# A change to a kernel

A Trainium2 kernel in raw Bass. Each change is traced through the code before it is run; then its result is given, and at the end why.

## The inputs

From the reference program:

~~~python
D_MODEL = 1024
BATCH = 1
SEQ = 2048
DEPTH = 1
DEC_BATCH = 8
DEC_SEQ = 8
PAST_LEN = 4096
PAGE_SIZE = 128
N_MIXERS = 4
W_GRP = D_MODEL // N_MIXERS
D_IN = 9 * W_GRP
LRU_HEADS = 4
LRU_HD = W_GRP // LRU_HEADS
LRU_CONV = 4
LRU_C = 8.0
SCONV_W = 3
S5_CH = 16
S5_GROUPS = W_GRP // S5_CH
S5_STATE = 64
ATT_HEADS = 4
HEAD_DIM = W_GRP // ATT_HEADS
PATTERNS = ((128, 1), (512, 4), (2048, 16))
MAX_WINDOW = 2048
Q_BLK = 128
REL_BUCKETS = 32
REL_MAX_DIST = 2048
N_GROUPS = 4
EXP_PER_GROUP = 8
N_EXPERTS = N_GROUPS * EXP_PER_GROUP
TOP_K = 2
D_EXPERT = 512
MOE_BLK = 128
EPS = 1e-6
NEG = -1e30
kernel_name = 'hybrid_parallel_groups_decode_step'
~~~

The reference program's inputs, by name, type and shape:

~~~text
x_prompt: float32 [1, 2048, 1024]
x_sample: float32 [8, 8, 1024]
c_prompt: float32 [1, 1024]
c_sample: float32 [8, 1024]
state_lru_h: float32 [1, 8, 256]
state_lru_conv: float32 [1, 8, 3, 256]
state_sconv: float32 [1, 8, 2, 256]
state_s5_re: float32 [1, 8, 16, 64]
state_s5_im: float32 [1, 8, 16, 64]
cache_win_k: float32 [1, 8, 2048, 4, 64]
cache_win_v: float32 [1, 8, 2048, 4, 64]
rel_bias: float32 [32, 4]
mod_w: float32 [1, 1024, 6144]
mod_b: float32 [1, 6144]
norm_mix: float32 [1, 1024]
norm_ffn: float32 [1, 1024]
w_in: float32 [1, 1024, 2304]
lru_conv_w: float32 [1, 4, 256]
lru_conv_b: float32 [1, 256]
lru_wa: float32 [1, 4, 64, 64]
lru_ba: float32 [1, 256]
lru_wx: float32 [1, 4, 64, 64]
lru_bx: float32 [1, 256]
lru_lambda: float32 [1, 256]
sconv_w: float32 [1, 3, 256]
s5_log_dt: float32 [1, 16]
s5_a_re: float32 [1, 16, 64]
s5_a_im: float32 [1, 16, 64]
s5_b_re: float32 [1, 16, 64, 16]
s5_b_im: float32 [1, 16, 64, 16]
s5_c_re: float32 [1, 16, 16, 64]
s5_c_im: float32 [1, 16, 16, 64]
s5_d: float32 [1, 256]
s5_glu_w: float32 [1, 256, 512]
s5_glu_b: float32 [1, 512]
q_norm: float32 [1, 64]
k_norm: float32 [1, 64]
out_norm: float32 [1, 1024]
w_out: float32 [1, 1024, 1024]
router_g_w: float32 [1, 1024, 4]
router_g_b: float32 [1, 4]
router_e_w: float32 [1, 1024, 32]
router_e_b: float32 [1, 32]
moe_w_gate: float32 [1, 32, 1024, 512]
moe_w_up: float32 [1, 32, 1024, 512]
moe_w_down: float32 [1, 32, 512, 1024]
~~~

## The kernel

This version passes the check below. Parts that the changes do not touch are left out, as marked.

~~~python
from contextlib import ExitStack
import numpy as np
import concourse.bass as bass
from concourse import mybir
F32 = mybir.dt.float32
I32 = mybir.dt.int32
ALU = mybir.AluOpType
ACT = mybir.ActivationFunctionType
AX = mybir.AxisListType
P = 128
D = 1024
KT = D // P
TP = 2048
NB, NS = 8, 8
T = TP + NB * NS
W = 256
NT = -(-T // P)
# ... lines 18 to 21 left out
NCP = TP // CL
NC = NCP + NB
GH = 8
# ... lines 25 to 44 left out
HB = 64
RUNB = T // 128 + 1
NBLK = 32 * RUNB + 1
LOW, HIGH = slice(0, HB), slice(HB, P)
assert NPAIR >= (2 * T + NE * (MOEB - 1)) // MOEB
DE = 512
FIRST = ["c_silu", "glu_done", "glu_gelu", "glu_y", "h_ready", "hs_ready", "ld_modw0", "ld_modw1",
# ... lines 52 to 55 left out
         "qk_ready", "qk_sq", "qk_sqrt", "qk_ss", "qkT_ready", "v_free", "v_mm", "s5_ang", "s5_et", "s5_ff", "s5_fin", "s5_g",
         "s5_h", "s5_kern", "s5_step", "s5_trig", "s5_y", "z_free", "z_mm", "norm1_ss", "hd_ready", "mod_out", "mod_turned", "rows_zero",
# ... lines 58 to 68 stand in the diff
    for step in schedule:
        base[step] = n
        n += tiles.get(step[0], 0)
    return base
def build(nc, A, O):
    with ExitStack() as ctx:
        sems = {}
        def S(name):
            name = AGAIN.get(name, name)
            if name not in sems:
                sems[name] = ctx.enter_context(nc.semaphore(name))
            return sems[name]
        def linker(eng, name):
            count = [0]
            def link(ins):
                count[0] += 1
                ins.then_inc(S(name), 1)
                eng.wait_ge(S(name), count[0])
            return link
        arena = ctx.enter_context(nc.sbuf_tensor("arena", [P, 53200], F32))
        top = [0]
        def take(n, at=None):
            if at is None:
                at = top[0]
                top[0] += n
            assert at + n <= 53200, (at, n)
            return arena[:, at:at + n]
        bank = [ctx.enter_context(nc.psum_tensor(f"bank{i}", [P, 512], F32)) for i in range(8)]
        ident = take(P)
# ... lines 98 to 109 left out
        s5_at = top[0]
# ... lines 111 to 125 left out
        h_at = top[0]
        hT = take(KT * T).rearrange("p (k t) -> p k t", k=KT)
        w_at = top[0]
# ... lines 129 to 147 left out
        top[0] = s5_at + 3072
        grow = take(3072).rearrange("p (n d) -> p n d", n=3)
        ts = take(2056, s5_at + 3072)
        mw = take(48).rearrange("p (n h) -> p n h", n=12)
        hsel = take(4)
        so = take(64)
        sst = take(4)
        assert top[0] <= h_at
        top[0] = h_at
        ssb = take(2048).rearrange("p (n k) -> p n k", n=4)
# ... lines 158 to 164 stand in the diff
        vc_at = top[0]
        xt = take(2 * 1024).rearrange("p (n d) -> p n d", n=2)
        x1 = take(2 * 1024).rearrange("p (n d) -> p n d", n=2)
# ... lines 168 to 171 left out
        spp = take(1288, vc_at + 5632)
        sov = take(256, vc_at + 6920)
        spt = take(11 * P).rearrange("p (n m) -> p n m", n=11)
        shift_s = take(1024, top[0] - 11 * P)
# ... lines 176 to 182 stand in the diff
        v1 = take(4096).rearrange("p (b c) -> p b c", b=16)
        v2 = take(4096).rearrange("p (b c) -> p b c", b=16)
# ... lines 185 to 197 stand in the diff
        rk = take(2 * P).rearrange("p (n i e) -> p n i e", n=2, i=4)
        gx, one4, pen = (take(16).rearrange("p (i e) -> p i e", i=4) for _ in range(3))
        m1, mn, dif, gp, p1 = (take(4) for _ in range(5))
        m2 = take(4)
        cnt, cbase, nblk, ends, starts, ones32, le, ohu, tu = (take(32) for _ in range(9))
        pay = take(NT * 8).bitcast(I32).rearrange("p (i k w) -> p i k w", i=NT, k=2)
        payf = take(NT * 8, top[0] - NT * 8).rearrange("p (i k w) -> p i k w", i=NT, k=2)
        slot = take(24).rearrange("p (n i k) -> p n i k", n=3, k=2)
        rowi = take(NT * 2).bitcast(I32).rearrange("p (i k) -> p i k", k=2)
        nP = take(1)
# ... lines 208 to 214 stand in the diff
        assert kc_at + 3 * 4096 <= vc_at + 4096
        yb = take(2 * 1024, vc_at + 6144).rearrange("p (s d) -> p s d", s=2)
        g2p = take(1024, vc_at + 8192)
        fac = take(1024, vc_at + 9216)
        assert vc_at + 8192 + 2048 <= m_at
        top[0] = s5_at
# ... lines 221 to 243 left out
        eps_c = sm[:, 399:400]
# ... lines 245 to 248 left out
        def dram(name, shape, dt=F32):
            return nc.dram_tensor(name, shape, dt).ap()
        mod_d = dram("mod_d", (9, 6144))
        z_d = dram("z_d", (12, P, T))
        y5_d = dram("y5_d", (2, P, T))
        mix_d = dram("mix_d", (6, P, T))
        qkT_d = dram("qkT_d", (4, P, T))
        tab_d = dram("tab_d", (4, L1 + L2 + L3))
        sk1_d = dram("sk1_d", (4, P, L1))
        sk2_d = dram("sk2_d", (4, P, L2))
# ... lines 259 to 264 stand in the diff
        def zc(i, *cs):
# ... lines 266 to 268 left out
        SCHEDULE = [("mod",), ("norm1",), *(("z", i, c) for c in range(3) for i in range(2)), ("modp", 0),
# ... lines 270 to 275 left out
                    ("gluo",), ("sqC",), *tile(0), *tile(1), ("tab",), ("outC",), ("Ac", 0), *tile(2), ("outCn",), ("A", 0), ("Aw", 0), ("Ac", 1),
# ... lines 277 to 283 stand in the diff
                k0 = max(n - 1, 0)
                BLOCKS.append((0, c, slice(n * QB, (n + 1) * QB), slice(k0 * QB, (n + 1) * QB), range(k0, n + 1)))
            for r in range(4):
# ... lines 287 to 295 stand in the diff
            if u in (28, 56):
                out.append(("so", u // 28 - 1))
            hf, n = divmod(u, 28)
            if hf < 2:
                for f, first in (("sS", 3), ("sV", 18)):
                    for p in range(2):
                        if 0 <= n - first - 6 * p < 3:
                            out.append((f, 2 * hf + p, n - first - 6 * p))
                if n == 13:
                    out += [("sB", hf), ("sE", hf)]
                if 15 <= n < 18:
                    out.append(("sT", hf, n - 15))
# ... lines 308 to 321 stand in the diff
            if (i, j) == (-1, 5):
                out.append(("grow", 1))
            if (i, j) == (0, 0):
# ... lines 325 to 331 stand in the diff
        ROUTE = {}
        for b, i in ((0, 8), (1, 10), (2, 13), (3, 17)):
            for j, names in ((2, RSTEPS[:1]), (4, RSTEPS[1:2]), (6, RSTEPS[2:4])):
                ROUTE.setdefault((i, j), []).extend((f, b) for f in names)
# ... lines 336 to 345 stand in the diff
            return range(4 * b, min(4 * b + 4, NT))
        ZN = {s[1:]: n for n, s in enumerate(s for s in SCHEDULE if s[0] == "z")}
        TILES = {"A": 10, "s5prep": 4, "s5a": 4, "s5b": 5, "s5c": 8, "outA": 5, "outB": 5, "outC": 5, "glu": 10, "qkt": 1, "tab": 7}
        base = ring_plan(SCHEDULE, TILES)
        RB = 4
        def mx(n):
# ... lines 352 to 369 left out
        def barrier(eng):
# ... lines 371 to 379 left out
                    eng.sem_inc(S("second_part"), 1)
# ... lines 381 to 386 stand in the diff
        def merged(i):
            return i + 1 - (i > OWN)
        def row_count(i):
            return T - TP if i == OWN else P
# ... lines 391 to 411 left out
        def _(sp):
            def mod(step):
# ... lines 414 to 417 left out
                def part(c):
                    t0, w = CHUNKS[c]
                    sp.dma_start(hT[:, :, t0:t0 + w], A["xT"][:, :, t0:t0 + w]).then_inc(S(f"ld_x{c}"), 16)
# ... lines 421 to 484 left out
            def bar(step, n):
# ... lines 486 to 514 left out
            def ldq(step, c):
# ... lines 516 to 518 left out
                sp.wait_ge(S("st_qkT"), 16 * min(4 * c + 4, NT))
# ... lines 520 to 526 left out
            def att_out(step, u):
# ... lines 528 to 533 left out
            def smp_out(step, hf):
                sp.wait_ge(S("smp_o"), hf + 1)
# ... lines 536 to 541 stand in the diff
                    for q in range(2):
                        sp.wait_ge(S(f"st_att{q}"), 64 * (t0 // 512 + 1))
                    sp.dma_start(ma[:, i % 2].rearrange("p q h c -> p q (h c)"),
                                 att_d[:, t0:t0 + P].rearrange("q t c -> t q c")).then_inc(S(f"ld_ma{i % 2}"), 16)
                else:
                    sp.wait_ge(S("st_smp"), 32)
# ... lines 548 to 565 stand in the diff
            def grows(step, own):
                if own:
                    sp.wait_ge(S("smp_o"), 2)
                    for rows_to, c in ((x1[0:64, OWN], 2), (h2[0:64, OWN], 4), (shift_s[0:64], 3)):
                        sample_rows(rows_to, c, "ld_rows_s")
            def row_out(step, i):
                r, t0 = row_count(i), row_at(i)
# ... lines 573 to 581 stand in the diff
                    sp.dma_start(w[s].rearrange("p k n -> p (k n)"), A[name][e]).then_inc(S(f"ld_{name}{s}"), 16)
            def pre(step):
                sp.wait_ge(S("att_s"), NU)
                sp.wait_ge(S("att_pv"), NU)
                weights_of(0, None)
            def stored(step):
                for q in range(2):
                    sp.wait_ge(S(f"st_x1{q}"), 16 * (9 - q))
                    sp.wait_ge(S(f"st_h2{q}"), 16 * (9 - q))
# ... lines 591 to 608 stand in the diff
            link = linker(pool, "pool_own")
            link(pool.memset(ones, 1.0))
            link(pool.memset(eps_c, EPS))
# ... lines 612 to 620 left out
            def load_xa(j):
                xa = ztile(XA, j)
                pool.dma_start(buf[5][:, 3:3 + TP], xa[:, 0:TP]).then_inc(S("ld_lru"), 16)
                pool.dma_start(buf[5][:, 3 + TP:3 + TP + 88].rearrange("p (b s) -> p b s", b=NB)[:, :, 3:11],
                               xa[:, TP:T].rearrange("p (b s) -> p b s", b=NB)).then_inc(S("ld_lru"), 16)
# ... lines 626 to 631 left out
            def conv(step, j):
                rows, st = slice(j * P, j * P + P), stage_a(j)
# ... lines 634 to 644 left out
            def scan(step, j):
                rows, st = slice(j * P, j * P + P), stage_a(j)
# ... lines 647 to 653 left out
            def sconv(step, j):
                rows, st = slice(j * P, j * P + P), stage_b(j)
# ... lines 656 to 699 left out
            def out(step):
                row = {"outAn": 0, "outBn": 2, "outCn": 4}[step[0]]
                pool.wait_ge(S("out_normed"), OUTN[step[0][:-1]])
                for j in range(2):
                    pool.dma_start(mix_d[row + j], buf[OUTS[step[0][3]][j]][:, 0:T]).then_inc(S("st_mixd"), 16)
            def bar(step, n):
# ... lines 706 to 709 left out
            def smp(step):
# ... lines 711 to 715 left out
                pool.dma_start(hsel, A["hsel"]).then_inc(S("ld_ts"), 16)
                def keys(b):
                    if b >= 2:
                        pool.wait_ge(S("smp_s"), b - 1)
                    pool.dma_start(kc[:, b % 2], A["kc"][b]).then_inc(S(f"ld_kc{b % 2}"), 16)
                def values(b):
                    if b >= 2:
                        pool.wait_ge(S("smp_pv"), b - 1)
                    pool.dma_start(vc[:, b % 2], A["vc"][b]).then_inc(S(f"ld_vc{b % 2}"), 16)
                    pool.dma_start(vn[0:8, b % 2], O["v"][TP + 8 * b:TP + 8 * b + 8]).then_inc(S(f"ld_vc{b % 2}"), 16)
                for f, b in ((keys, 0), (keys, 1), (values, 0), (values, 1), (keys, 2), (keys, 3), (keys, 4), (keys, 5), (values, 2), (values, 3),
                             (values, 4), (values, 5), (keys, 6), (keys, 7)):
# ... lines 728 to 743 stand in the diff
                pool.dma_start(tok_v[:, NBLK - 1:NBLK, :], dflt[:, 0:1, :]).then_inc(S("st_dflt"), 16)
# ... lines 745 to 756 left out
            def scatter(step, b):
                if b == 0:
                    pool.wait_ge(S("st_dflt"), 32)
                pool.wait_ge(S("pay_ready"), b + 1)
                pool.wait_ge(S("dest_ready"), b + 1)
                for i in batch(b):
                    r = row_count(i)
                    for k in range(2):
                        pool.indirect_dma_start(out=tok_d, out_offset=bass.IndirectOffsetOnAxis(ap=rowi[0:r, i, k:k + 1], axis=0),
                                                in_=pay[0:r, i, k], in_offset=None).then_inc(S("st_tok"), 16)
            def moe(step):
# ... lines 768 to 772 left out
                    pool.tensor_copy(tokc[:, s:s + 1].unsqueeze(1), toks[:, bass.ds(b, 1), 0:1]).then_inc(S("tok_copied"), 1)
# ... lines 774 to 777 left out
                def factors(n, s):
                    b = entry(pool, blk, n, 0, NBLK - 1)
                    pool.tensor_copy(cur[:, s:s + 1], toks[:, bass.ds(b, 1), 2:4]).then_inc(S("cur_copied"), 1)
                def add(n, s):
# ... lines 782 to 785 left out
                    pool.tensor_copy(sidx[:, s:s + 1].unsqueeze(1), toks[:, bass.ds(b, 1), 1:2]).then_inc(S("sid_copied"), 1)
                    pool.wait_ge(S("sid_copied"), n + 1)
# ... lines 788 to 790 left out
                    pool.wait_ge(S("yH"), n + 1)
# ... lines 792 to 794 left out
                def body(it):
                    last = isinstance(it, int) and it == LAST
                    for s in range(2):
                        n = it * 2 + s
                        if not last:
                            gather(n + 4, s)
# ... lines 801 to 806 stand in the diff
                pool.wait_ge(S("route_done"), 1)
# ... lines 808 to 823 left out
                pool.dma_start(O["y"][TP:T], grow_s[0:64, 2]).then_inc(S("st_fin"), 16)
# ... lines 825 to 828 left out
        def _(act):
# ... lines 830 to 833 left out
                act.sem_inc(S("c_silu"), 1)
# ... lines 835 to 845 left out
            def norm1(step):
# ... lines 847 to 854 left out
                def rstd(*cs):
# ... lines 856 to 862 left out
                def affine(c):
# ... lines 864 to 866 left out
                    for k in range(AFK):
                        link(act.activation(hT[:, k, t0:t0 + w], hT[:, k, t0:t0 + w], ACT.Identity,
                                            bias=modT[:, k, 0:1], scale=1.0))
# ... lines 870 to 993 left out
            def bar(step, n):
# ... lines 995 to 1007 left out
            def att_exp(step, u):
                w = 128 * len(BLOCKS[u // 4][4])
                act.wait_ge(S("att_max"), u + 1)
                link(act.activation(ssb[:, u % 4, 0:w], ssb[:, u % 4, 0:w], ACT.Exp, bias=ost[:, (u // 4) % 2, u % 4, 64:65], scale=-1.0,
                                    accum_out=ost[:, (u // 4) % 2, u % 4, 65:66]))
                act.sem_inc(S("att_exp"), 1)
            def att_turned(step, u):
                if u % 2:
                    w = 128 * len(BLOCKS[u // 4][4])
# ... lines 1017 to 1023 stand in the diff
                link(act.activation(spp, sss, ACT.Exp, bias=sst[:, 1:2], accum_out=sst[:, 2:3]))
# ... lines 1025 to 1032 left out
            def mrg_exp(step, i):
                if i != OWN:
                    act.wait_ge(S("mrg_d"), merged(i))
                    link(act.activation(mw[:, 4:6], mw[:, 2:4], ACT.Exp))
# ... lines 1037 to 1045 stand in the diff
                act.wait_ge(S("b7_full"), B7[step] + 1)
                if i >= 2:
                    act.wait_ge(S("prj_mm"), 2 * (i - 1))
# ... lines 1049 to 1051 left out
                act.sem_inc(S("odT_ready"), 1)
            def x1_squares(step, i):
                r = row_count(i)
                act.wait_ge(S("x1_ready"), i + 1)
# ... lines 1056 to 1068 left out
            def logits(step, i):
# ... lines 1070 to 1079 left out
            def ranks(step, b):
# ... lines 1081 to 1088 left out
            def moe(step):
# ... lines 1090 to 1141 left out
        def _(dve):
            link = linker(dve, "dve_own")
            TT, STT, TS = dve.tensor_tensor, dve.scalar_tensor_tensor, dve.tensor_scalar
# ... lines 1145 to 1462 left out
                dve.sem_inc(S("glu_y"), 1)
# ... lines 1464 to 1499 left out
            def att_max(step, u):
# ... lines 1501 to 1507 left out
                if u >= 4:
                    dve.wait_ge(S("att_pT"), u - 3)
                dve.wait_ge(S("att_s"), u + 1)
                m = ost[:, (u // 4) % 2, u % 4, 64:65]
                link(dve.tensor_tensor_reduce(out=ssb[:, u % 4, 0:w], in0=bank[u % 2][:, 0:w], in1=tab[:, tab.shape[1] - w:],
                                              scale=-1.0, scalar=3e38, op0=ALU.add, op1=ALU.min, accum_out=m))
                dve.sem_inc(S("att_max"), 1)
            def att_turned(step, u):
                if u % 2 == 0:
                    w = 128 * len(BLOCKS[u // 4][4])
# ... lines 1518 to 1525 stand in the diff
                    dve.wait_ge(S("att_pv"), u + 1)
                    link(dve.tensor_copy(ost[:, bk % 2, :, 0:64], bank[4][:, 0:256].rearrange("p (h c) -> p h c", h=4)))
                    dve.sem_inc(S("att_o"), 1)
            def smp(step):
# ... lines 1530 to 1536 left out
                dve.sem_inc(S("qb_ready"), 1)
# ... lines 1538 to 1552 left out
            def smp_out(step, hf):
# ... lines 1554 to 1561 left out
                dve.sem_inc(S("smp_o"), 1)
            def grows(step, own):
                if own:
                    dve.wait_ge(S("ld_rows_s"), 16 * 3)
# ... lines 1566 to 1571 stand in the diff
                    return
                dve.wait_ge(S(f"ld_ma{i % 2}"), 16 * (i // 2 + (i % 2 == 0)))
                m = ma[:, i % 2]
# ... lines 1575 to 1579 left out
            def mrg_sum(step, i):
                r = row_count(i)
                o = od[0:r, i % 2]
                if i >= 2:
                    dve.wait_ge(S("b7_full"), B7["mo", i - 2] + 1)
                if i != OWN:
                    m = ma[:, i % 2]
                    e1, e2, den, w1, w2 = (mw[:, n] for n in (4, 5, 6, 7, 8))
                    dve.wait_ge(S("mrg_e"), merged(i))
# ... lines 1589 to 1596 left out
                    link(TT(osq.rearrange("p (h c) -> p h c", h=4), m[:, 1, :, 0:64], bc(w2, 64), ALU.mult))
# ... lines 1598 to 1612 stand in the diff
                if q == 0 and i >= 2:
# ... lines 1614 to 1627 stand in the diff
                ss = mw[0:r, 11, 0:1]
# ... lines 1629 to 1640 left out
            def route_group(step, b):
# ... lines 1642 to 1660 left out
            def route_first(step, b):
# ... lines 1662 to 1664 left out
            def route_second(step, b):
# ... lines 1666 to 1685 left out
                dve.sem_inc(S("pay_ready"), 1)
# ... lines 1687 to 1729 left out
                dve.sem_inc(S("ut_ready"), 1)
# ... lines 1731 to 1742 left out
            def moe(step):
# ... lines 1744 to 1794 left out
            run({"modp": modp, "s5par": s5par, "norm1": norm1, "Ac": conv, "Ap": lru, "As": scan, "B": sconv, "s5tab": s5tab,
# ... lines 1796 to 1802 stand in the diff
            mm = pe.matmul
# ... lines 1804 to 1962 left out
            def tab(step):
                pe.wait_ge(S("ld_tab"), 32)
                for c in range(7):
# ... lines 1966 to 1968 left out
                    mm(mx(n)[0:4, 0:w], rbx[0:33], tabc[0:33, 512 * c:512 * c + w], start=True, stop=True).then_inc(S("mx_full"), 1)
            def att_scores(step, u):
# ... lines 1971 to 1977 left out
                mm(bank[u % 2][:, 0:128 * len(vt)], qkT[rr, h // 2, q], qkT[rr, 2 + h // 2, k], start=True, stop=True).then_inc(S("att_s"), 1)
            def att_turn(step, u):
                vt = BLOCKS[u // 4][4]
# ... lines 1981 to 1988 stand in the diff
                h, bk = u % 4, u // 4
                v = v2 if ps else v1
                pe.wait_ge(S("att_ptA" if u % 2 else "att_ptV"), u // 2 + 1)
# ... lines 1992 to 1996 left out
                ins.then_inc(S("att_pv"), 1)
            def smp_scores(step, pair, c):
                hf, p = divmod(pair, 2)
                two = [(b, slice(32 * (b % 4), 32 * (b % 4) + 32)) for b in (2 * pair, 2 * pair + 1)]
                if c == 0:
                    for b, rr in two:
                        pe.wait_ge(S(f"ld_kc{b % 2}"), 16 * (b // 2 + 1))
                    pe.wait_ge(S("qb_ready"), 1)
                if hf and p == 0:
                    pe.wait_ge(S("smp_pt"), 3)
                    if c == 2:
                        pe.wait_ge(S("smp_o"), 1)
# ... lines 2009 to 2041 left out
            def mrg_turn(step, i):
                r = row_count(i)
                pe.wait_ge(S("mrg_o"), i + 1)
                if B7[step]:
                    pe.wait_ge(S("b7_free"), B7[step])
                else:
                    pe.wait_ge(S("smp_o"), 2)
# ... lines 2049 to 2070 stand in the diff
                pe.wait_ge(S("b7_free"), B7[step])
# ... lines 2072 to 2075 left out
            def logits(step, i):
# ... lines 2077 to 2081 left out
                mm(bank[7][0:r, 0:36], ones[0:1, 0:r], rb[0:1, :], start=False, stop=True).then_inc(S("b7_full"), 1)
            def ranks(step, b):
# ... lines 2084 to 2089 left out
                mm(bank[7][:, P:P + 32 * n], ones, mf, start=True, stop=True).then_inc(S("b7_full"), 1)
            def units(step):
                pe.wait_ge(S("ut_ready"), 1)
                pe.wait_ge(S("prj_free"), 2 * NT)
                pe.transpose(bank[6][0:8, 0:P], q8, ident).then_inc(S("ut_mm"), 1)
            def moe(step):
# ... lines 2096 to 2123 left out
                def up(n, s, w, full):
# ... lines 2125 to 2137 left out
                    for k in range(KT):
                        gate = mm(bank[2][HIGH, :], xgT[:, s, k, LOW], wg[w][:, k, :], start=(k == 0), stop=(k == KT - 1), tile_position=(0, HB))
# ... lines 2140 to 2180 left out
                                             ("y_mm", it * 2 + 1, 2)])
# ... lines 2182 to 2188 stand in the diff
    large = 16 + (np.log(nf / 16) / np.log(2048 / 16) * 16).astype(np.int32)
# ... lines 2190 to 2200 left out
        add = np.where(n > 0, np.log(np.maximum(n, 1)), NEG)
        out.append(np.concatenate([oh, add[None]], axis=0))
# ... lines 2203 to 2210 left out
def layout(i):
# ... lines 2212 to 2222 left out
    half = lambda v: np.asarray(v)[0].reshape(2, P).T
# ... lines 2224 to 2241 left out
    st = lambda v: np.concatenate([v[0].T, v[0].T], axis=0)
# ... lines 2243 to 2272 left out
    A = {n: nc.dram_tensor(n, a.shape, mybir.dt.from_np(a.dtype), kind="ExternalInput").ap() for n, a in arrays.items()}
# ... lines 2274 to 2288 left out
~~~

## The check

Each version is built for the chip and then run in the instruction-level simulator with its race detector on. The run must end, and the outputs must be finite and agree with the reference within bounds. A version can fail by a data race, a semaphore race, a deadlock, NaN or inf, wrong values, a read of memory that it has not written, or a refusal by the build. The simulator fills memory that was never written with NaN and refuses most reads of bytes that still belong to an earlier tile.

## Change 1, to the kernel above

~~~diff
--- before.py
+++ after.py
@@ -58,11 +58,13 @@
          "ld_gb", "tab_done"]
 SECOND = ["att_exp", "att_max", "att_o", "att_pT", "att_ptA", "att_ptV", "att_pv", "att_s", "dest_ready", "g_mm",
           "b7_full", "b7_free", "h2T_ready", "h2_ready", "h2_stored", "hT_mm", "hT_ready", "h_ready2", "mrg_d",
-          "mrg_e", "mrg_o", "mrg_rstd", "mrg_ss", "odT_ready", "prj_free", "prj_mm", "qb_ready",
+          "mrg_e", "mrg_o", "mrg_rstd", "odT_ready", "prj_free", "prj_mm", "qb_ready",
           "route_const", "route_done", "rt_e", "rt_mm", "rt_oh", "silu", "smp_exp", "smp_max", "smp_o", "smp_pT",
           "smp_pt", "smp_pv", "smp_s", "u_mm", "x1_ready", "x1_rstd", "xT_mm", "xtA", "xtV",
           "yA", "yV", "y_mm",
-          "yH", "tok_copied", "cur_copied", "sid_copied", "pay_ready", "ut_ready", "ut_mm"]
+          "yH", "tok_copied", "cur_copied", "sid_copied", "pay_ready", "ut_ready", "ut_mm",
+          "w_mm", "w_free", "w_out", "w_scaled", "w2_ready", "ld_ww", "ld_wx0", "ld_wx1", "ld_wx2", "ld_wx3",
+          "st_wx0", "st_wx1", "st_wx2", "st_wx3"]
 AGAIN = dict(zip(SECOND, FIRST))
 def ring_plan(schedule, tiles):
     base, n = {}, 0
@@ -158,7 +160,9 @@
         pt = take(2048).rearrange("p (n k) -> p n k", n=4)
         ost = take(2 * 264).rearrange("p (n h c) -> p n h c", n=2, h=4)
         kc_at = top[0]
-        wo = take(8192).rearrange("p (k n) -> p k n", k=KT)
+        top[0] += 8192
+        w2 = take(2048, kc_at).rearrange("p (k n) -> p k n", k=2)
+        w2g = take(2048, kc_at + 2048).rearrange("p (k n) -> p k n", k=2)
         kc = take(2 * 2560, kc_at).rearrange("p (n h k) -> p n h k", n=2, h=2)
         sss = take(1288, kc_at + 5120)
         qb = take(512, kc_at + 6408).rearrange("p (b n m) -> p b n m", b=NB, n=2)
@@ -176,7 +180,9 @@
         rw = take(288).rearrange("p (k n) -> p k n", k=KT)
         rb = take(36)
         osq = take(256)
+        nrow_at = top[0]
         nrow = take(1024)
+        WB = [take(512, at) for at in (kc_at + 6920, kc_at + 7432, vc_at + 7176, nrow_at, nrow_at + 512, s5_at + 5128)]
         assert top[0] <= m_at
         top[0] = m_at
         qkT = take(4 * T).rearrange("p (n t) -> p n t", n=4)
@@ -185,13 +191,14 @@
         grow_s = take(3072, m_at).rearrange("p (n d) -> p n d", n=3)
         mixl = take(2 * 768).rearrange("p (n k t) -> p n k t", n=2, k=6)
         ma = take(2 * 528).rearrange("p (n q h c) -> p n q h c", n=2, q=2, h=4)
+        xw = take(4 * 512, top[0] - 2 * 528).rearrange("p (n c) -> p n c", n=4)
+        junk = mixl[:, 0, 0:2].rearrange("p k t -> p (k t)")
         od = take(2 * 256).rearrange("p (n c) -> p n c", n=2)
         odt = take(2 * 256).rearrange("p (n k t) -> p n k t", n=2, k=2)
         assert top[0] <= 53200
-        rt_at = h_at + 4 * NBLK
         toks = take(4 * NBLK, h_at).bitcast(I32).rearrange("p (b w) -> p b w", w=4)
-        dflt = take(4 * (NBLK - 1), h_at).bitcast(I32).rearrange("p (b w) -> p b w", w=4)
-        top[0] = rt_at
+        top[0] = kc_at + 4096
+        dflt = take(4 * (NBLK - 1)).bitcast(I32).rearrange("p (b w) -> p b w", w=4)
         tri = take(P)
         io32 = take(32)
         oh1, oh2, em, tt, R = (take(P).rearrange("p (i e) -> p i e", i=4) for _ in range(5))
@@ -208,7 +215,7 @@
         cols = take(16)
         q8 = take(8)
         io_i = take(33).bitcast(I32)
-        assert top[0] <= kc_at
+        assert top[0] <= vc_at
         w0 = [take(4096, m_at + 3072 + 4096 * n) for n in range(3)]
         w1 = [take(4096, kc_at + 4096 * n) for n in range(3)]
         wg, wu, wd = ([w[n].rearrange("p (k n) -> p k n", k=k) for w in (w0, w1)] for n, k in ((0, KT), (1, KT), (2, 4)))
@@ -259,6 +266,7 @@
         sk3_d = dram("sk3_d", (4, NS, L3))
         att_d = dram("att_d", (2, TP, 264))
         smp_d = dram("smp_d", (NB, 4, NS, 64))
+        xp_d = dram("xp_d", (T, D))
         h2_d = dram("h2_d", (T, D))
         tok_d = dram("tok_d", (P * NBLK, 4), I32)
         tok_v = tok_d.rearrange("(p b) w -> p b w", p=P)
@@ -277,7 +285,9 @@
                     *tile(3), ("tabs", 0), ("Ap", 0), ("As", 0), *tile(4), *tile(5), ("A", 1), ("Aw", 1), *tile(6), ("tabs", 1), ("Ap", 1), ("As", 1), *tile(7),
                     ("sqA",), ("B", 0), *tile(8), ("outA",), ("outAn",), *tile(9), ("tabs", 2), ("B", 1), *tile(10), ("sqB",), *tile(11), ("outB",),
                     ("outBn",), *tile(12), *tile(13), ("ldq", 0), *tile(14), ("ldq", 1), *tile(15), ("ldq", 2), *tile(16), *tile(17), *tile(18),
-                    ("ldq", 3), ("ldq", 4), ("bar", 1), ("smp",)]
+                    ("ldq", 3), ("ldq", 4), ("bar", 1), ("smp",), ("ww", 0), ("wl", 0), ("wi", 0), ("wi", 1), ("wi", 2), ("wi", 3), ("wl", 1)]
+        WFIRST = 2
+        ONEBANK = 80
         BLOCKS = []
         for c in range(4):
             for n in range(4 * c, 4 * c + 4):
@@ -287,9 +297,35 @@
                 BLOCKS.append((1, c, slice(r + 4 * QB * c, r + 4 * (QB * (c + 1) - 1) + 1, 4),
                                slice(r, r + 4 * (QB * (c + 1) - 1) + 1, 4), range(4 * r, 4 * r + c + 1)))
         NU = 4 * len(BLOCKS)
+        NW = 2 * NT
+        WAT = [WFIRST + 40 * q + (2 * p + 2 if p else 0) for q in range(2) for p in range(NT)]
+        WITEMS = []
+        for n in range(NW):
+            WITEMS += [("x", n)] + ([("gate", n), ("g1", n)] if n % NT == 0 else [])
+        XI = {n: m for m, (f, n) in enumerate(WITEMS) if f == "x"}
+        def w_at(n):
+            return TP if n % NT == 0 else P * (n % NT - 1)
+        def w_rows(n):
+            return T - TP if n % NT == 0 else P
+        def later(u):
+            out = [("we", n) for n in range(NW) if WAT[n] + 2 == u]
+            return out + [("wsc", n // NT) for f, n in out if n % NT == 0]
+        def partial(u):
+            out = []
+            for n in range(NW):
+                if u in (WAT[n], WAT[n] + 1):
+                    out.append(("w", n, u - WAT[n]))
+                if u == WAT[n] and n + 1 < NW and n:
+                    out.append(("wl", n + 1))
+                if u == WAT[n] + 3:
+                    out.append(("wst", n))
+                    out += [("wi", m) for m in range(4, len(WITEMS)) if XI[n] <= m - 4 and (n + 1 == NW or m - 4 < XI[n + 1])]
+                if n == NT - 1 and u == WAT[n] + 2:
+                    out.append(("ww", 1))
+            return out
         def unit(u):
-            pair = [("au", u), ("au", u + 1)] if u % 2 == 0 else []
-            return [(f, n) for f, n in [("ao", u - 3), *pair, ("at", u - 1), ("ap", u - 2)] if 0 <= n < NU]
+            pair = [("au", u), *((f, n) for f, n in later(u)), ("au", u + 1)] if u % 2 == 0 else []
+            return [(f, n) for f, n in [("ao", u - 3), *pair, ("at", u - 1), ("ap", u - 2)] if f in ("we", "wsc") or 0 <= n < NU]
         VPART = ((0, 4), (4, 8), (8, 11))
         def sample(u):
             out = []
@@ -308,14 +344,14 @@
             return out
         def tiles(i, j):
             out = [[("pe", i - 1, 1), ("x", i - 1), ("m1", i + 1)],
-                   [("m2", i + 1), ("l", i - 2), ("mx", i + 1), ("xt", i)],
-                   [("m3", i + 1)],
+                   [("m2", i + 1), ("l", i - 2), ("xt", i)],
+                   [],
                    [("n3", i - 1)],
                    [("pe", i, 0), ("ma", i + 2), ("st", i - 1)],
                    [("mo", i + 1)],
                    [("t", i - 1, 0)],
                    [("t", i - 1, 1)]][j]
-            out = [("p", i, j // 4, j % 4)] + out
+            out = ([("p", i, j // 4)] if j % 4 == 3 else []) + out
             out = [s for s in out if 0 <= s[1] < NT]
             if (i, j) == (-1, 4):
                 out.append(("growv", 0))
@@ -325,7 +361,7 @@
                 out.append(("growv", 1))
             if (i, j) == (7, 0):
                 out.append(("rinit",))
-            if (i, j) == (9, 5):
+            if (i, j) == (12, 1):
                 out.append(("pre",))
             return out + ROUTE.get((i, j), [])
         RSTEPS = ["r0", "r1", "r2", "re", "rk", "r3", "r4", "sc"]
@@ -336,10 +372,14 @@
             for j, names in ((0, RSTEPS[4:6]), (2, RSTEPS[6:])):
                 ROUTE.setdefault((i + (b < 3), j if b < 3 else 7), []).extend((f, b) for f in names)
         ROUTE.setdefault((NT + 1, 2), []).extend([("w1",)] + [(f, 4) for f in RSTEPS] + [("ut",)])
-        FIRST_ROW = 48
-        for u in range(FIRST_ROW + 8 * (NT + 4)):
-            i, j = divmod(u - FIRST_ROW, 8)
-            SCHEDULE += unit(u) + sample(u) + (tiles(i - 2, j) if i >= 0 else [])
+        FIRST_ROW = max(WAT) + 2
+        BOTH = NU + 3 - FIRST_ROW
+        for u in range(NU + 3 + 8 * (NT + 4) - 2 * BOTH):
+            SCHEDULE += unit(u) + sample(u) + partial(u)
+            n = u - FIRST_ROW
+            for g in (2 * n, 2 * n + 1) if n < BOTH else (n + BOTH,):
+                if g >= 0:
+                    SCHEDULE += tiles(g // 8 - 2, g % 8)
         B7 = {s: n for n, s in enumerate(s for s in SCHEDULE if s[0] in ("mo", "t", "l", "rk"))}
         SCHEDULE += [("moe",)]
         def batch(b):
@@ -381,6 +421,9 @@
             return f
         def rows(i):
             return min(P, T - i * P)
+        def turned(u):
+            w = 128 * len(BLOCKS[u // 4][4])
+            return bank[2][:, 256 * (u % 2):256 * (u % 2) + w] if u < ONEBANK else bank[2 + u % 2][:, 0:w]
         OWN = 1
         def row_at(i):
             return TP if i == OWN else P * (i - (i > OWN))
@@ -536,6 +579,8 @@
                 sp.dma_start(smp_d[4 * hf:4 * hf + 4].rearrange("b h s c -> (b h s) c"), so).then_inc(S("st_smp"), 16)
             def row_att(step, i):
                 t0 = row_at(i)
+                if i == 0:
+                    parts_stored()
                 if i >= 2:
                     sp.wait_ge(S("mrg_o"), i - 1)
                 if i != OWN:
@@ -548,18 +593,48 @@
                     for b in range(NB):
                         sp.dma_start(od[8 * b:8 * b + 8, i % 2].rearrange("p (h c) -> p h c", h=4),
                                      smp_d[b].rearrange("h s c -> s h c")).then_inc(S("ld_od"), 16)
-            def row_in(step, i):
-                r, t0 = row_count(i), row_at(i)
-                if i >= 2:
-                    sp.wait_ge(S("prj_mm"), 2 * (i - 1))
-                sp.dma_start(mixl[:, i % 2, :, 0:r], mix_d[:, :, t0:t0 + r].rearrange("k p t -> p k t")).then_inc(S(f"ld_mix{i % 2}"), 16)
+            def part_mix(step, n):
+                r, t0 = w_rows(n), w_at(n)
+                if n >= 2:
+                    sp.wait_ge(S("w_mm"), n - 1)
+                sp.dma_start(mixl[:, n % 2, :, 0:r], mix_d[:, :, t0:t0 + r].rearrange("k p t -> p k t")).then_inc(S(f"ld_mix{n % 2}"), 16)
+            def part_weights(step, q):
+                if q:
+                    sp.wait_ge(S("w_mm"), NT)
+                for k in range(6):
+                    sp.dma_start(WB[k], A["w_out"][:, k, 512 * q:512 * q + 512]).then_inc(S("ld_ww"), 16)
+            def part_row(step, m):
+                f, n = WITEMS[m]
+                c = slice(512 * (n // NT), 512 * (n // NT) + 512)
+                if m >= 4:
+                    f4, n4 = WITEMS[m - 4]
+                    if f4 == "x":
+                        sp.wait_ge(S(f"st_wx{m % 4}"), 16 * sum(1 for e in range(m % 4, m - 3, 4) if WITEMS[e][0] == "x"))
+                    elif f4 == "gate":
+                        sp.wait_ge(S("w_out"), n4 + 1)
+                    else:
+                        sp.wait_ge(S("w_scaled"), 6 * (n4 // NT) + 6)
+                done = S(f"ld_wx{m % 4}")
+                if f == "x":
+                    sp.dma_start(xw[0:w_rows(n), m % 4], A["x"][w_at(n):w_at(n) + w_rows(n), c]).then_inc(done, 16)
+                elif f == "gate":
+                    sp.dma_start(xw[0:64, m % 4], mod_d[1:9, 2 * D + c.start:2 * D + c.stop].unsqueeze(1).broadcast_to([NB, NS, 512])).then_inc(done, 16)
+                else:
+                    sp.dma_start(xw[:, m % 4], mod_d[0:1, 2 * D + c.start:2 * D + c.stop].broadcast_to([P, 512])).then_inc(done, 16)
+            def part_out(step, n):
+                r, t0, m = w_rows(n), w_at(n), XI[n]
+                sp.wait_ge(S("w_out"), n + 1)
+                sp.dma_start(xp_d[t0:t0 + r, 512 * (n // NT):512 * (n // NT) + 512], xw[0:r, m % 4]).then_inc(S(f"st_wx{m % 4}"), 16)
+            def parts_stored():
+                for s in range(4):
+                    sp.wait_ge(S(f"st_wx{s}"), 16 * sum(1 for m in XI.values() if m % 4 == s))
             def row_x(step, i):
                 r, t0 = row_count(i), row_at(i)
                 if i < 2:
                     sp.wait_ge(S("smp_o"), 2)
                 else:
                     sp.wait_ge(S("x1_ready"), i - 1)
-                sp.dma_start(xt[0:r, i % 2], A["x"][t0:t0 + r]).then_inc(S(f"ld_xt{i % 2}"), 16)
+                sp.dma_start(xt[0:r, i % 2], xp_d[t0:t0 + r]).then_inc(S(f"ld_xt{i % 2}"), 16)
             def sample_rows(out, c, done):
                 rows_of = mod_d[1:9, c * D:(c + 1) * D]
                 sp.dma_start(out, rows_of.unsqueeze(1).broadcast_to([NB, NS, D])).then_inc(S(done), 16)
@@ -573,9 +648,11 @@
                 sp.wait_ge(S("h2_ready"), i + 1)
                 sp.dma_start(O["y"][t0:t0 + r], x1[0:r, i % 2]).then_inc(S(f"st_x1{i % 2}"), 16)
                 sp.dma_start(h2_d[t0:t0 + r], h2[0:r, i % 2]).then_inc(S(f"st_h2{i % 2}"), 16)
-            def weights_of(e, free):
+            def weights_of(e, free, names=("wg", "wu", "wd")):
                 s = e % 2
                 for name, used_by, w in (("wg", "g_mm", wg), ("wu", "u_mm", wu), ("wd", "y_mm", wd)):
+                    if name not in names:
+                        continue
                     if e >= 2:
                         sp.wait_ge(S(f"ld_{name}{s}"), 16 * (e // 2))
                         sp.wait_ge(S(used_by), free)
@@ -591,18 +668,20 @@
                 sp.sem_inc(S("h2_stored"), 1)
                 sp.dma_start(g2p, mod_d[0:1, 5 * D:6 * D].broadcast_to([P, D])).then_inc(S("ld_g2"), 16)
                 sp.wait_ge(S("b7_free"), B7["l", NT - 1] + 1)
-                weights_of(1, None)
+                weights_of(1, None, ("wg", "wd"))
                 sp.dma_start(grow_s[0:64, 0], O["y"][TP:T]).then_inc(S("ld_fin"), 16)
                 sample_rows(grow_s[0:64, 1], 5, "ld_fin")
             def moe(step):
                 sp.wait_ge(S("route_done"), 1)
+                sp.wait_ge(S("st_tok"), 16 * 2 * NT)
+                weights_of(1, None, ("wu",))
                 for e in range(2, NE):
                     weights_of(e, entry(sp, wfree, e - 2, 1, NPAIR + 1))
                 for name in ("wg", "wu", "wd"):
                     for s in range(2):
                         sp.wait_ge(S(f"ld_{name}{s}"), 16 * NE // 2)
             run({"mod": mod, "modp": modp, "z": z, "wq": wq, "qkv": qkv, "qkt": qkt, "tabl": tabl, "tabs": tab, "ldq": ldq, "bar": bar,
-                 "ao": att_out, "so": smp_out, "ma": row_att, "mx": row_in, "xt": row_x, "st": row_out, "grow": grows,
+                 "ao": att_out, "so": smp_out, "ma": row_att, "ww": part_weights, "wl": part_mix, "wi": part_row, "wst": part_out, "xt": row_x, "st": row_out, "grow": grows,
                  "pre": pre, "w1": stored, "moe": moe})
         @block.gpsimd
         def _(pool):
@@ -728,16 +807,15 @@
                     f(b)
                 pool.dma_start(rw, A["rw"]).then_inc(S("ld_wo"), 16)
                 pool.dma_start(rb[0:1], A["rb"]).then_inc(S("ld_wo"), 16)
-                pool.dma_start(nrow, A["nffn"].broadcast_to([P, D])).then_inc(S("ld_rows"), 16)
                 values(6)
                 values(7)
                 pool.wait_ge(S("smp_exp"), 2)
-                pool.dma_start(wo, A["w_out"]).then_inc(S("ld_wo"), 16)
+                pool.dma_start(w2, A["w_out"][:, 6:8]).then_inc(S("ld_wo"), 16)
+                pool.wait_ge(S("w_mm"), NW)
+                pool.dma_start(nrow, A["nffn"].broadcast_to([P, D])).then_inc(S("ld_rows"), 16)
                 for q, c in enumerate((2, 4, 3)):
                     pool.dma_start(grow[:, q], mod_d[0:1, c * D:(c + 1) * D].broadcast_to([P, D])).then_inc(S("ld_rows"), 16)
             def rinit(step):
-                pool.wait_ge(S("att_pT"), NU)
-                pool.wait_ge(S("att_pv"), NU)
                 link(pool.memset(dflt, 0))
                 link(pool.iota(dflt[:, :, 1], pattern=[[0, NBLK - 1]], base=T, channel_multiplier=1))
                 pool.dma_start(tok_v[:, 0:NBLK - 1, :], dflt).then_inc(S("st_dflt"), 16)
@@ -801,6 +879,8 @@
                         add(n, s)
                         if not last:
                             factors(n + 2, s)
+                pool.wait_ge(S("att_pT"), NU)
+                pool.wait_ge(S("att_pv"), NU)
                 pool.wait_ge(S("st_tok"), 16 * 2 * NT)
                 pool.dma_start(toks, tok_v).then_inc(S("ld_toks"), 16)
                 pool.wait_ge(S("h2_stored"), 1)
@@ -1017,7 +1097,7 @@
                     act.wait_ge(S("att_pT"), u + 1)
                     if u >= 4:
                         act.wait_ge(S("att_pv"), u - 3)
-                    link(act.copy(pt[:, u % 4, 0:w], bank[2 + u % 2][:, 0:w]))
+                    link(act.copy(pt[:, u % 4, 0:w], turned(u)))
                     act.sem_inc(S("att_ptA"), 1)
             def smp_exp(step, hf):
                 act.wait_ge(S("smp_max"), hf + 1)
@@ -1037,9 +1117,13 @@
                     act.sem_inc(S("mrg_e"), 1)
             def mrg_rstd(step, i):
                 r = row_count(i)
-                act.wait_ge(S("mrg_ss"), i + 1)
-                link(act.activation(mw[0:r, 9, 0:1], mw[0:r, 9, 0:1], ACT.Ln, bias=eps_c[0:r], scale=1.0 / W))
-                link(act.activation(mw[0:r, 9, 0:1], mw[0:r, 9, 0:1], ACT.Exp, scale=-0.5))
+                ss = mw[0:r, 9, i % 2:i % 2 + 1]
+                act.wait_ge(S("mrg_o"), i + 1)
+                if i >= 2:
+                    act.wait_ge(S("prj_free"), 2 * (i - 1))
+                link(act.activation(junk[0:r], od[0:r, i % 2], ACT.Square, accum_out=ss))
+                link(act.activation(ss, ss, ACT.Ln, bias=eps_c[0:r], scale=1.0 / W))
+                link(act.activation(mw[0:r, 0, i % 2:i % 2 + 1], ss, ACT.Exp, scale=-0.5))
                 act.sem_inc(S("mrg_rstd"), 1)
             def mrg_turned(step, i):
                 r = row_count(i)
@@ -1518,8 +1602,31 @@
                     dve.wait_ge(S("att_pT"), u + 1)
                     if u >= 4:
                         dve.wait_ge(S("att_pv"), u - 3)
-                    link(dve.tensor_copy(pt[:, u % 4, 0:w], bank[2 + u % 2][:, 0:w]))
+                    link(dve.tensor_copy(pt[:, u % 4, 0:w], turned(u)))
                     dve.sem_inc(S("att_ptV"), 1)
+            def part_add(step, n):
+                r, m = w_rows(n), XI[n]
+                x = xw[0:r, m % 4]
+                dve.wait_ge(S("w_mm"), n + 1)
+                dve.wait_ge(S(f"ld_wx{m % 4}"), 16 * (m // 4 + 1))
+                if n % NT == 0:
+                    gate = xw[0:r, (m + 1) % 4]
+                    dve.wait_ge(S(f"ld_wx{(m + 1) % 4}"), 16 * ((m + 1) // 4 + 1))
+                    link(TT(gate, bank[3][0:r], gate, ALU.mult))
+                    dve.sem_inc(S("w_free"), 1)
+                    link(TT(x, gate, x, ALU.add))
+                else:
+                    link(TT(x, bank[3][0:r], x, ALU.add))
+                    dve.sem_inc(S("w_free"), 1)
+                dve.sem_inc(S("w_out"), 1)
+            def part_scale(step, q):
+                m = XI[NT * q] + 2
+                dve.wait_ge(S("w_mm"), NT * q + 1)
+                dve.wait_ge(S("ld_ww"), 16 * 6 * (q + 1))
+                dve.wait_ge(S(f"ld_wx{m % 4}"), 16 * (m // 4 + 1))
+                for k in range(6):
+                    link(TT(WB[k], WB[k], xw[:, m % 4], ALU.mult))
+                    dve.sem_inc(S("w_scaled"), 1)
             def att_out(step, u):
                 if u % 4 == 3:
                     bk = u // 4
@@ -1566,6 +1673,9 @@
                     link(STT(nrow[0:64], h2[0:64, OWN], 1.0, nrow[0:64], ALU.add, ALU.mult))
                 else:
                     dve.wait_ge(S("ld_rows"), 16 * 4)
+                    dve.wait_ge(S("ld_wo"), 48)
+                    link(TT(w2g, w2, grow[:, 0].unsqueeze(1).broadcast_to([P, 2, D]), ALU.mult))
+                    dve.sem_inc(S("w2_ready"), 1)
                     link(STT(grow[:, 1], grow[:, 1], 1.0, nrow, ALU.add, ALU.mult))
             def mrg_max(step, i):
                 if i == OWN:
@@ -1598,15 +1708,6 @@
                     link(TT(o, o, osq, ALU.add))
                 else:
                     dve.wait_ge(S("ld_od"), 16 * NB)
-                ss = mw[0:r, 9, 0:1]
-                link(dve.tensor_tensor_reduce(out=osq[0:r], in0=o, in1=o, scale=1.0, scalar=0.0, op0=ALU.mult, op1=ALU.add, accum_out=ss))
-                dve.sem_inc(S("mrg_ss"), 1)
-            def mrg_norm(step, i):
-                r = row_count(i)
-                o = od[0:r, i % 2]
-                ss = mw[0:r, 9, 0:1]
-                dve.wait_ge(S("mrg_rstd"), i + 1)
-                link(TS(o, o, ss, None, ALU.mult))
                 dve.sem_inc(S("mrg_o"), 1)
             def prj_gate(step, i, q):
                 r = row_count(i)
@@ -1614,14 +1715,18 @@
                     dve.wait_ge(S(f"st_x1{i % 2}"), 16 * (i // 2))
                 c = slice(512 * q, 512 * q + 512)
                 dve.wait_ge(S("prj_mm"), 2 * i + q + 1)
-                gate = x1[0:r, i % 2, c] if i == OWN else grow[:, 0, c]
-                link(TT(x1[0:r, i % 2, c], bank[5 + q][0:r], gate, ALU.mult))
+                if q == 0:
+                    dve.wait_ge(S("mrg_rstd"), i + 1)
+                    dve.wait_ge(S(f"ld_xt{i % 2}"), 16 * (i // 2 + 1))
+                x, y, rstd = xt[0:r, i % 2, c], x1[0:r, i % 2, c], mw[0:r, 0, i % 2:i % 2 + 1]
+                if i == OWN:
+                    link(STT(y, bank[5 + q][0:r], rstd, y, ALU.mult, ALU.mult))
+                    link(TT(y, y, x, ALU.add))
+                else:
+                    link(STT(y, bank[5 + q][0:r], rstd, x, ALU.mult, ALU.add))
                 dve.sem_inc(S("prj_free"), 1)
-            def x1_sum(step, i):
-                r = row_count(i)
-                dve.wait_ge(S(f"ld_xt{i % 2}"), 16 * (i // 2 + 1))
-                link(TT(x1[0:r, i % 2], x1[0:r, i % 2], xt[0:r, i % 2], ALU.add))
-                dve.sem_inc(S("x1_ready"), 1)
+                if q:
+                    dve.sem_inc(S("x1_ready"), 1)
             def x1_norm(step, i):
                 r = row_count(i)
                 scale, shift = (nrow[0:r], shift_s[0:r]) if i == OWN else (grow[:, 1], grow[:, 2])
@@ -1796,7 +1901,7 @@
                  "s5prep": s5prep, "s5a": s5_in, "s5b": s5_turn, "gluy": gluy, "gluo": gluo, "outAn": out, "outBn": out, "outCn": out,
                  "qkv": qkv, "qkn": qkn, "bar": barrier(dve),
                  "au": att_max, "at": att_turned, "ao": att_out, "smp": smp, "sB": smp_max, "so": smp_out, "growv": grows,
-                 "m1": mrg_max, "m2": mrg_sum, "m3": mrg_norm, "pe": prj_gate, "x": x1_sum, "n3": x1_norm, "r0": route_group, "r1": route_first, "r2": route_second,
+                 "m1": mrg_max, "m2": mrg_sum, "pe": prj_gate, "we": part_add, "wsc": part_scale, "n3": x1_norm, "r0": route_group, "r1": route_first, "r2": route_second,
                  "r3": route_gates, "r4": route_slots, "ut": units, "moe": moe})
         @block.tensor
         def _(pe):
@@ -1981,8 +2086,11 @@
                 pe.wait_ge(S("att_exp"), u + 1)
                 if u >= 2:
                     pe.wait_ge(S("att_ptA" if u % 2 else "att_ptV"), u // 2)
+                if u == ONEBANK:
+                    pe.wait_ge(S("att_ptA"), u // 2)
+                    pe.wait_ge(S("w_free"), NW)
                 for c in range(len(vt)):
-                    ins = pe.transpose(bank[2 + u % 2][:, c * P:(c + 1) * P], ssb[:, u % 4, c * P:(c + 1) * P], ident)
+                    ins = pe.transpose(turned(u)[:, c * P:(c + 1) * P], ssb[:, u % 4, c * P:(c + 1) * P], ident)
                 ins.then_inc(S("att_pT"), 1)
             def att_pv(step, u):
                 ps, n, q, k, vt = BLOCKS[u // 4]
@@ -2049,22 +2157,33 @@
                 for k in range(2):
                     ins = pe.transpose(bank[7][:, k * P:k * P + r], od[0:r, i % 2, k * P:(k + 1) * P], ident[0:r, 0:r])
                 ins.then_inc(S("b7_full"), 1)
-            def prj(step, i, q, part):
+            def part(step, n, half):
+                r = w_rows(n)
+                if half == 0:
+                    pe.wait_ge(S(f"ld_mix{n % 2}"), 16 * (n // 2 + 1))
+                    if n:
+                        pe.wait_ge(S("w_free"), n)
+                    if n % NT == 0:
+                        pe.wait_ge(S("ld_ww"), 16 * 6 * (n // NT + 1))
+                for k in range(3 * half, 3 * half + 3):
+                    if n % NT == 1:
+                        pe.wait_ge(S("w_scaled"), 6 * (n // NT) + k + 1)
+                    ins = mm(bank[3][0:r], mixl[:, n % 2, k, 0:r], WB[k], start=(k == 0), stop=(k == 5))
+                if half:
+                    ins.then_inc(S("w_mm"), 1)
+            def prj(step, i, q):
                 r = row_count(i)
-                if part == 0:
-                    if q == 0:
-                        pe.wait_ge(S(f"ld_mix{i % 2}"), 16 * (i // 2 + 1))
-                    if i:
-                        pe.wait_ge(S("prj_free"), 2 * i - 1 + q)
-                    else:
-                        pe.wait_ge(S("ld_wo"), 48)
-                if part == 3 and q == 0:
+                w = w2 if i == OWN else w2g
+                if i:
+                    pe.wait_ge(S("prj_free"), 2 * i - 1 + q)
+                else:
+                    pe.wait_ge(S("smp_o"), 2)
+                    pe.wait_ge(S("w2_ready"), 1)
+                if q == 0:
                     pe.wait_ge(S("odT_ready"), i + 1)
-                for k in (2 * part, 2 * part + 1):
-                    l = mixl[:, i % 2, k, 0:r] if k < 6 else odt[:, i % 2, k - 6, 0:r]
-                    ins = mm(bank[5 + q][0:r], l, wo[:, k, 512 * q:512 * q + 512], start=(k == 0), stop=(k == KT - 1))
-                if part == 3:
-                    ins.then_inc(S("prj_mm"), 1)
+                for k in range(2):
+                    ins = mm(bank[5 + q][0:r], odt[:, i % 2, k, 0:r], w[:, k, 512 * q:512 * q + 512], start=(k == 0), stop=(k == 1))
+                ins.then_inc(S("prj_mm"), 1)
             def h2_turn(step, i, q):
                 r = row_count(i)
                 pe.wait_ge(S("h2_ready"), i + 1)
@@ -2182,7 +2301,7 @@
             run({"modp": modp, "norm1": norm1, "z": z, "A": lru, "s5prep": s5prep, "s5a": s5_in, "s5b": s5_turn, "s5c": s5_out,
                  "glu": glu, "outA": out, "outB": out, "outC": out, "qkv": qkv, "qkt": qkt, "bar": barrier(pe),
                  "tab": tab, "au": att_scores, "at": att_turn, "ap": att_pv, "sS": smp_scores, "sT": smp_turn, "sV": smp_pv,
-                 "mo": mrg_turn, "p": prj, "t": h2_turn, "l": logits, "rk": ranks, "ut": units, "moe": moe})
+                 "mo": mrg_turn, "w": part, "p": prj, "t": h2_turn, "l": logits, "rk": ranks, "ut": units, "moe": moe})
 def _bucket(n):
     n = np.asarray(n).astype(np.int32)
     nf = np.maximum(n, 1).astype(np.float32)
~~~

### Trace

1. The hunks in order.
- SECOND: drops `mrg_ss`, adds `w_*`, `w2_ready`, `ld_ww`, `ld_wx0..3`, `st_wx0..3`.
- Arena: `wo` becomes `w2`/`w2g`. Six `WB` buffers, `xw` (over `ma`, `od`, `odt`) and `junk` (over `mixl`) are added. `dflt` and the routing tables move to `kc_at + 4096`.
- DRAM: new `xp_d`.
- Schedule: `w`, `we`, `wsc`, `wl`, `wi`, `wst`, `ww`; the tile rows run at double rate for the first BOTH steps from FIRST_ROW.
- `turned(u)`: the attention transposes share `bank[2]` below u = 80.
- SP: partial loads and stores, `parts_stored`, and a later `wu` load for expert 1.
- Pool: later `nrow` load, and attention waits moved from `rinit` to `moe`.
- ACT: the squares move into `mrg_rstd`.
- DVE: `part_add`, `part_scale`, scaling of `w2g`, and a fused `prj_gate`.
- PE: `part` into `bank[3]`, and `prj` with two k steps.

2. Schedule numbers: T = 2112, NT = 17, NW = 34. BLOCKS holds 16 + 16 = 32, so NU = 128. WAT is 2, 6, 8, ..., 36, then 42, 46, ..., 76. FIRST_ROW is 78 and BOTH is 53. The loop runs u up to 193, where g = 114 + 53 = 167 = 8·21 − 1, the last tile step. Each `we` falls on an even u, which `unit` emits. The last store is at u = 79, and the first `ma` load (g = 4) is at u = 80. The SP order is consistent.

3. Does the space hold? `dflt` is 4·544 = 2176 words, ending at kc_at + 6272. The tables then take 128 + 32 + 640 + 256 + 48 + 20 + 4 + 288 + 136 + 24 + 34 + 1 + 16 + 8 + 33 = 1668, ending at 7940, below `vc_at` at 8192. The margin is 252 words, 1008 bytes. `xw` needs 2048 words from the start of `ma`; `ma` + `od` + `odt` is 1056 + 512 + 512 = 2080. Both fit.

4. Does `WB` overlap live data? `qb` ends at kc_at + 6920, where WB[0] starts; WB[1] ends at 7944. `sov` ends at vc_at + 7176, where WB[2] starts. `ts` ends at s5_at + 5128, where WB[5] starts. Pool reloads `nrow` and `grow` only after `pool.wait_ge(S("w_mm"), NW)`. Whether `spt` reaches WB[2] depends on the omitted lines 168 to 171. The printed neighbours are clear.

5. Scaling WB in place: matmul 0 uses raw weights for the sample rows. `part_scale` waits `w_mm` at 1, and matmul 1 waits `w_scaled` at k + 1 for each k. For q = 1, SP reloads after `w_mm` 17, PE waits `ld_ww` at 192 for n = 17, and the second scale waits `w_mm` 18. Raw and scaled reads are separated.

6. The `xw` ring: WITEMS has 38 items. Reuse of a slot waits its store, or `w_out`, or `w_scaled`, according to the previous item. The k-th `ld_wx` wait is 16·(m//4 + 1), with the next load gated behind it. Before `ma` 0, `parts_stored` waits all stores. `bank[3]` passes through `w_mm`/`w_free`, and at u = 80 PE waits `w_free` = 34 before `turned` takes `bank[3]` back. That handover closes.

7. Removed waits: `rinit` lost its attention waits, but `dflt` now lies over `kc`/`sss`/`WB`, released by `smp_exp` 2 and `w_mm` 34 earlier on Pool. `toks` at `h_at` still overlaps `ssb`/`pt`; `moe` now waits `att_pT` and `att_pv` at 128 before loading it. `wu` of expert 1 over the tables waits `route_done` and all 34 scatters. These are covered as printed.

8. `mrg_rstd` writes `mw[0:r, 0, i % 2]`. Whether `mrg_max` uses row 0 of `mw` is in omitted lines 1575 to 1579, so this stays undecided. ACT's read of `od` is finished before reuse: DVE waits `mrg_rstd` in `prj_gate(i, 0)` before `mrg_sum(i + 2)`.

9. Can PE write `bank[2]` while another engine reads it? Below u = 80, `turned(u)` is `bank[2][:, 256 * (u % 2):...]`: even units use columns 0 to 255, odd units 256 to 511, all 128 partitions. Before the change these were banks 2 and 3. The Trainium skill's PSUM page says a collision goes by bank and quadrant; disjoint columns do not avoid it.

10. The waits for u = 4: `att_exp` ≥ 5, then `att_ptV` ≥ 2, which says units 0 and 2 have been copied by DVE. Unit 3 was transposed into columns 256 on, and ACT copies it with `act.copy(pt[:, u % 4, 0:w], turned(u))`, signalling `att_ptA` = 2. `att_turn(4)` has no wait on `att_ptA` = 2.

11. Could another PE wait order it? PE's order near there is `au` 4, `au` 5, `at` 3, `ap` 2, then `at` 4, `ap` 3. `ap` 2 waits `att_ptV` = 2, again unit 2. The wait for unit 3's copy is in `ap` 3, after `at` 4. On ACT, `exp` 4 and `exp` 5 precede the copy of unit 3, so `att_exp` = 5 does not imply that copy either. The `part` matmuls wait on `w_free`, signalled by DVE; DVE's stream contains no wait on unit 3's ACT copy ahead of it that would help.

12. Odd u = 5: PE waits `att_ptA` ≥ 2 (unit 3), while DVE may still be copying unit 4 from columns 0 to 255 of the same bank. The middle unit 40 repeats step 10 with `att_ptA` for unit 39 missing. Only u = 80 adds `att_ptA` = 40. The copy of u − 1 starts when its transpose ends, just as PE goes on through `ap(u − 2)` to `at(u)`, so overlap is likely, not merely conceivable.

13. Weighing: the partial-projection ring, the table moves and the moved waits close on printed lines, apart from two places in omitted lines. The shared `bank[2]` does not close: PE writes one half while ACT or DVE reads the other, with no semaphore between them, for most units from u = 1 to 79. The bytes differ, so the values would survive if the simulator judged only by bytes. By the bank rule it is a conflict. The forecast is a PSUM bank conflict in the attention transposes.

Verdict before the run: it fails with a data race (chance of passing: 35 in 100).

### Result

The version failed with a data race.

~~~text
PsumBankConflict: PSUM bank conflict (core 0): DVE READ(bank2) and the earlier PE WRITE(bank2) both use PSUM bank 2, partitions 0-31, and nothing orders them: the earlier instruction is PE instruction #1138 and engine DVE is only synchronized with PE instructions through #1135.
Prior Instruction I-12012 :  PE Matmult wait:S[c_silu]>=2 out=[dt.float32@bank2_set+256:[[512, 128], [1, 128]]] in=[dt.float32@arena_set:[[53200, 128], [1, 128]], dt.float32@arena_set+9145:[[53200, 128], [1, 128]]] start_tensor_calc=True stop_tensor_calc=True is_transpose=True tile_size=(128, 128) tile_position=(0, 0)  update:S[glu_y]++1
Current Instruction I-7327 : DVE TensorCopy wait:S[glu_y]>=1 out=[dt.float32@arena_set+10681:[[53200, 128], [1, 128]]] in=[dt.float32@bank2_set:[[512, 128], [1, 128]]]  update:S[dve_own]++1
~~~

## Trying a fix

Step 9 found this bank conflict, and steps 10 to 12 its missing waits. PE #1138 transposes unit 1 into `bank2_set+256` while DVE copies unit 0; DVE is synchronized only through PE #1135. Each `att_turn(u)`, u = 1 to 80, must wait for copy u − 1.

~~~diff
--- before.py
+++ after.py
@@ -2087,6 +2087,7 @@
                 if u >= 2:
                     pe.wait_ge(S("att_ptA" if u % 2 else "att_ptV"), u // 2)
+                if 1 <= u <= ONEBANK:
+                    pe.wait_ge(S("att_ptV" if u % 2 else "att_ptA"), (u + 1) // 2)
                 if u == ONEBANK:
-                    pe.wait_ge(S("att_ptA"), u // 2)
                     pe.wait_ge(S("w_free"), NW)
                 for c in range(len(vt)):
~~~

Odd u now waits for the DVE copy and even u for the ACT copy, at count (u + 1) // 2, so bank 2 has one user at a time. Copy u − 1 stands one unit before `att_turn(u)` in the schedule and needs only `att_pv` of u − 4, so no cycle should arise. The remaining risk is a fault hidden behind this first one: row 0 of `mw` or the `WB` neighbours in left-out lines. Chance of passing: 77 in 100.

The patched version passed the check.

The run confirms that the added waits close the bank conflict; the patched version was not run on a chip. It cures the fault and gives up the overlap of a transpose with the preceding copy below u = 80. The forecast says the copy "needs only `att_pv` of u − 4"; it also waits `att_pT` at u. At u = 80 the wait on copy 79 stood already. The code shows no further place to mend.

## Why change 1 failed

By the PSUM page of the Trainium skill, two engines in one bank and quadrant collide even at disjoint columns, with an error and mostly wrong reads, so on a chip the copied values can come out wrong when they overlap (not run).

In the kernel before the change, units alternated between banks 2 and 3, so PE's wait for the copy two units back sufficed.

The trace in hindsight. Steps 9 to 12 decided it, and they hold. The worked case was u = 4 against unit 3's ACT copy; the message names the first pair, one parity over.

Two slips. The first is in step 2: "The loop runs u up to 193". The bound is 193, so the last u is 192, where g = 114 + 53 = 167 as the step says. The second is in step 7, which lays `dflt` over `WB`: by step 3 `dflt` ends at kc_at + 6272, and `WB[0]` starts at kc_at + 6920, so it is the routing tables behind `dflt` that lie over `WB[0]` and `WB[1]`.

Step 4 (`spt`) and step 8 (`mw` row 0) rested on left-out lines, and step 11 partly did, for the DVE stream. The pass of the patched version settles steps 4 and 8 for the simulator, and no second fault was named.

To carry over. When a change packs two PSUM buffers into column halves of one bank, check that any two accesses by different engines to the same quadrant of that bank are ordered, reads and writes alike, whichever columns they touch: the Trainium skill's PSUM page counts a collision by bank and quadrant.
